# A change to a kernel

A Trainium2 kernel in raw Bass. Each change is traced through the code before it is run; then its result is given, and at the end why.

## The inputs

From the reference program:

~~~python
D_MODEL = 1024
BATCH = 1
SEQ = 512
DEPTH = 1
DEC_BATCH = 8
DEC_SEQ = 4
PAST_LEN = 1024
PAGE_SIZE = 128
D_CONV = D_MODEL // 2
CONV_GROUPS = 8
CONV_W = 3
N_HEADS = 4
HEAD_DK = 64
HEAD_DV = 2 * HEAD_DK
D_ATTN = N_HEADS * HEAD_DV
D_MIX = D_CONV + D_ATTN
D_IN = 3 * D_CONV + 3 * D_ATTN
N_MEM = 256
MEM_HEADS = 4
MEM_DH = D_MODEL // MEM_HEADS
D_FF = 2816
FFN_W = 3
REL_BUCKETS = 32
REL_MAX_EXACT = 16
REL_MAX_DIST = 128
Q_BLOCK = 128
EPS = 1e-6
NEG = -1e30
kernel_name = "hymba_conv_diffattn_decoder_step"
~~~

The reference program's inputs, by name, type and shape:

~~~text
x_prompt: float32 [1, 512, 1024]
x_sample: float32 [8, 4, 1024]
mem_prompt: float32 [1, 256, 1024]
cache_k: float32 [1, 80, 128, 4, 128]
cache_v: float32 [1, 80, 128, 4, 128]
page_table: int32 [8, 8]
state_conv_mix: float32 [1, 8, 2, 512]
state_conv_ffn: float32 [1, 8, 2, 5632]
cache_mem_k: float32 [1, 8, 256, 4, 256]
cache_mem_v: float32 [1, 8, 256, 4, 256]
rel_bias: float32 [32, 4]
norm_mix_w: float32 [1, 1024]
w_in: float32 [1, 1024, 3072]
conv_mix_w: float32 [1, 3, 512]
conv_mix_b: float32 [1, 512]
lambda_q1: float32 [1, 64]
lambda_k1: float32 [1, 64]
lambda_q2: float32 [1, 64]
lambda_k2: float32 [1, 64]
subln_w: float32 [1, 128]
w_out: float32 [1, 1024, 1024]
norm_cross_w: float32 [1, 1024]
norm_mem_w: float32 [1, 1024]
w_cq: float32 [1, 1024, 1024]
w_ckv: float32 [1, 1024, 2048]
w_co: float32 [1, 1024, 1024]
norm_ffn_w: float32 [1, 1024]
w_up: float32 [1, 1024, 5632]
conv_ffn_w: float32 [1, 3, 5632]
conv_ffn_b: float32 [1, 5632]
w_down: float32 [1, 2816, 1024]
norm_final_w: float32 [1024]
~~~

## The kernel

This version passes the check below. Parts that the changes do not touch are left out, as marked.

~~~python
from contextlib import ExitStack
import numpy as np
import concourse.bass as bass
from concourse import mybir
F32 = mybir.dt.float32
F32R = mybir.dt.float32r
I32 = mybir.dt.int32
ALU = mybir.AluOpType
ACT = mybir.ActivationFunctionType
AX = mybir.AxisListType
P = 128
D_MODEL, SEQ, DEC_BATCH, DEC_SEQ, PAST, PAGE = 1024, 512, 8, 4, 1024, 128
D_CONV, HEADS, DK, DV, N_MEM, D_FF, BUCKETS = 512, 4, 64, 128, 256, 2816, 32
MEM_DH = D_MODEL // HEADS
EPS, NEG = 1e-6, -1e30
LAM_INIT = 0.2
KT = D_MODEL // P
CT = D_CONV // P
FT = D_FF // P
HALF_P, HALF_S = SEQ // 2, DEC_BATCH * DEC_SEQ // 2
HALF = HALF_P + HALF_S
TOK = 2 * HALF
BLOCK = [0, P, HALF + HALF_S, HALF + HALF_S + P]
NPAGES = PAST // PAGE
GROUPS, GB = 2, 4
SELF_UNITS = SEQ // P * HEADS
FFN_GROUPS = [range(0, 4), range(4, 8), range(8, 12), range(12, 16), range(16, 22)]
PAIRED = list(range(5, 20, 2))
DIST = 384
W_RING, W_HI_RING = 4, 3
C_PAGE_RING = 8
VEC_ROWS = 5 * KT + 3 * CT + CT + 1
V_MIX, V_CROSS, V_MEM, V_FFN, V_FINAL = 0, KT, 2 * KT, 3 * KT, 4 * KT
V_CW, V_CB, V_SUB = 5 * KT, 5 * KT + 3 * CT, 5 * KT + 4 * CT
def bucket_onehot():
    import math
    m = np.zeros((BUCKETS + 1, DIST), np.float32)
    for col in range(DIST):
        n = col - (P - 1)
        if n < 0:
            m[BUCKETS, col] = 1.0
            continue
        big = 16 + int(np.float32(np.log(np.float32(max(n, 1) / 16.0))) / np.float32(math.log(8.0)) * 16) if n >= 16 else n
        m[min(big, BUCKETS - 1), col] = 1.0
    return m
def row_columns():
    m = np.zeros((P, 5), np.float32)
    for r in range(P):
        if r % 32 < 16:
            m[r, (r % 32) // DEC_SEQ] = 1.0
        else:
            m[r, 4] = 1.0
    return m
OUT_AND_KEYS = [("out", n) for n in range(5)]
OUT_AND_KEYS += [("mem", 0), ("out", 5), ("mem", 1), ("out", 6), ("mem", 2), ("out", 7)]
OUT_AND_KEYS += [("mem", n) for n in range(3, KT)]
LAST_DOWN = f"down{len(FFN_GROUPS) - 1}"
def make_ffn_order():
    order = []
    for g, group in enumerate(FFN_GROUPS):
        for j, i in enumerate(group):
            beside = [(f"down{g - 1}", "add", n) for n in (2 * j, 2 * j + 1)] if g and j < 4 else []
            if i in PAIRED:
                q = PAIRED.index(i)
                order += [("prod", q, r) for r in (1, 2)] + beside[:1] + [("prod", q, r) for r in (5, 6)]
                order += beside[1:] + [("prod", q, r) for r in (7, 3, 4)]
            else:
                order += [("up", "gate", i), ("up", "up", i)] + beside
    return order + [(LAST_DOWN, "add", n) for n in range(KT)]
FFN_ORDER = make_ffn_order()
def make_tiles():
    tiles = []
    def add(phase, kind, i, weight, row0, rows, col):
        tiles.append(dict(phase=phase, kind=kind, i=i, weight=weight, row0=row0, kt=rows // P,
                          col=col, first=all(w["phase"] != phase for w in tiles), n=len(tiles)))
    for h in range(HEADS):
        add("in", "q", h, "w_in", 0, D_MODEL, 3 * D_CONV + h * P)
    for h in range(HEADS):
        add("in", "k", h, "w_in", 0, D_MODEL, 3 * D_CONV + 512 + h * P)
    for h in range(HEADS):
        add("in", "v", h, "w_in", 0, D_MODEL, 3 * D_CONV + 1024 + h * P)
    for c in range(CT):
        for j, kind in ((1, "gc"), (2, "u"), (0, "gb")):
            add("in", kind, c, "w_in", 0, D_MODEL, j * D_CONV + c * P)
    for phase, n in OUT_AND_KEYS:
        add(phase, "add" if phase == "out" else "mem", n, "w_out" if phase == "out" else "w_ckv", 0, D_MODEL, n * P)
    for n in range(KT):
        add("cq", "cq", n, "w_cq", 0, D_MODEL, n * P)
    for n in range(KT, 2 * KT):
        add("mem", "value", n - KT, "w_cv", 0, D_MODEL, 0)
    for n in range(KT):
        add("co", "add", n, "w_co", 0, D_MODEL, n * P)
    for phase, kind, i in FFN_ORDER:
        if phase == "prod":
            continue
        if phase == "up":
            add("up", kind, i, "w_up", 0, D_MODEL, i * P + (D_FF if kind == "up" else 0))
        else:
            group = FFN_GROUPS[int(phase[4:])]
            add(phase, "add", i, "w_down", group[0] * P, len(group) * P, i * P)
    return tiles
TILES = make_tiles()
TILE = {(t["phase"], t["kind"], t["i"]): t["n"] for t in TILES}
FIRST_BY_HALF, AFTER_IN = TILE["in", "gb", 0], TILE["out", "add", 0]
BY_HALF = range(FIRST_BY_HALF, AFTER_IN)
VALUES = range(TILE["mem", "value", 0], TILE["mem", "value", KT - 1] + 1)
FFN_FIRST = TILE[FFN_ORDER[0]]
PRODUCTS = [(q, r) for phase, q, r in FFN_ORDER if phase == "prod"]
BY_ACT, BY_DVE = (1, 5, 6, 4), (2, 7, 3)
ACT_LATER = [i for i in range(len(FFN_GROUPS[0]), FT) if i not in PAIRED and i < FFN_GROUPS[-1][4]]
def make_schedule():
    s = []
    def tile(phase, kind, i):
        s.append(("tile", TILE[phase, kind, i]))
    first, second, third = (TILE["in", "q", h] for h in range(3))
    s += [("apply", "in", 0)] + [("first_split", n, 0, 2) for n in (first, second, third)]
    s += [("part", n, 0) for n in (first, second, third)]
    for k in range(1, KT):
        s.append(("apply", "in", k))
        if k <= 3:
            s.append(("first_split", k - 1, 2, KT))
        s += [("part", n, k) for n in (first, second, third)[:3 if k < 4 else 2]]
    s += [("squares", k, "x") for k in range(KT)] + [("first_split", 3, 0, KT), ("norm", "in")]
    s += [("part", third, k) for k in range(4, KT)]
    tile("in", "q", 0)
    tile("in", "q", 1)
    tile("in", "q", 2)
    s += [("setup_2",), ("bias",)]
    tile("in", "q", 3)
    s += [("near",), ("q_blocks",), ("new_bias",)]
    def keys(g, kq):
        return [("k_score", g, kq, h) for h in range(HEADS)]
    beside = [keys(0, kq) for kq in range(4)]
    beside[3] += [("s_soft", 0), ("s_scale", 0)]
    beside.append([("s_turn", 0)])
    beside += [[("v_out", h - 1), ("s_pv", 0, h - 1)] for h in range(1, HEADS + 1)]
    tiles = [("in", kind, h) for kind in ("k", "v") for h in range(HEADS)] + [("in", "gc", 0)]
    for f, steps in zip(tiles, beside, strict=True):
        tile(*f)
        s.extend(steps)
    s += [("half_tile", TILE["in", "u", 0]), *keys(1, 0), ("s_new", 0), ("s_norm", 0)]
    tile("in", "u", 0)
    s += [("conv", 0, 0), ("conv", 0, 1)]
    units = [(i, h) for i in range(SEQ // P) for h in range(HEADS)]
    behind_scores = {t: [t] for t in range(len(units) + 1)}
    for t, step in ((1, ("conv", 0, 2)), (2, ("mix", 0)), (3, ("mix_lo", 0)), (4, ("s_scale", 1)), (5, ("s_turn", 1)), (6, ("conv", 1, 2)),
                    (8, ("mix", 1)), (8, ("p_lo", 0)), (9, ("mix_lo", 1)),
                    (12, ("conv", 2, 2)), (14, ("mix", 2)), (15, ("mix_lo", 2))):
        behind_scores[t].insert(0, step)
    for t, step in ((10, ("s_out", 0)), (11, ("s_out", 1)), (12, ("p_out", 1)), (15, ("p_out", 2))):
        behind_scores[t].append(step)
    at_end = {1: [("s_rows", 0)] + keys(1, 1), 2: keys(1, 2), 3: keys(1, 3) + [("s_soft", 1)],
              5: [("s_pv", 1, 0), ("conv", 1, 0), ("conv", 1, 1)], 6: [("s_pv", 1, 1)], 7: [("s_pv", 1, 2), ("p_out", 0)],
              8: [("s_pv", 1, 3), ("s_new", 1), ("s_norm", 1)], 9: [("s_rows", 1)],
              10: [("s_lo", 0)], 11: [("s_lo", 1), ("conv", 2, 0), ("conv", 2, 1)], 12: [("p_lo", 1)], 15: [("p_lo", 2)]}
# ... lines 156 to 170 left out
    def split_due():
        while parts_due:
            s.append(("split_hi", parts_due.pop()))
# ... lines 174 to 202 left out
        tile(phase, "add" if phase == "out" else "mem", n)
# ... lines 204 to 222 left out
    behind = [[] for _ in range(12)]
    late = [[] for _ in range(12)]
    scale = {}
    for g in range(GROUPS):
# ... lines 227 to 232 left out
        behind[soft + 1].append(("cs_turn", g))
        late[soft + 1].append(("cs_pv", g, 0))
        behind[soft + 2 + g] += [("cs_pv", g, 1), ("cs_copy", g)]
        late[soft + 2 + g].append(("cs_out", g))
    for j in range(12):
        if j < 8:
            s.append(("c_score", *units[j]))
        if j == 0:
            s.append(("cq_blocks",))
        if j == 8:
            s += behind.pop(8)
            behind.insert(8, [])
        if 1 <= j < 9:
            s.append(("c_turn", *units[j - 1]))
        fill = [("tile", TILE["mem", "value", j])] if j < 8 else [("c_pv", 2 * j - 16)]
        if j == 0:
            s += fill + behind[j]
        else:
            s += behind[j]
            if j < 8:
                s.append(("c_mix", *units[j]))
            if j > 8:
                s.append(("c_pv", 2 * j - 17))
            if j in scale:
                s.append(("cs_scale", scale[j]))
            s += fill + late[j]
            if j in (4, 8):
                s.append(("mv_split", j // 5))
        if j == 0:
            s.append(("c_mix", *units[0]))
    s.append(("c_pv", KT - 1))
    for n in range(KT):
        tile("co", "add", n)
        if n:
            s += [("apply", "up", n - 1), ("squares", n - 1, "x")]
    s += [("apply", "up", KT - 1), ("squares", KT - 1, "x"), ("sum_split", "up")]
    def split_next(n):
        return [("w_hi", n + 2)] if n + 2 < len(TILES) else [], [("w_lo", n + 2)] if n + 2 < len(TILES) else []
    s.append(("pair_load", 0))
    at = 0
    for j, (phase, kind, n) in enumerate(FFN_ORDER):
        if phase == LAST_DOWN:
            break
        if phase == "prod":
            q, r, i = kind, n, PAIRED[kind]
            s.append(("prod", q, r))
            if r == 2:
                s += [("pair_out", q, 1), ("pair_out", q, 2)]
            if r == 6:
                s += [("pair_out", q, 5), ("pair_out", q, 6)]
            if r == 3:
                s += [("pair_out", q, 7), ("pair_out", q, 3), ("up_in", i, 0), ("w_lo", late)]
            if r == 4:
                s += [("taps", i, 0), ("pair_out", q, 4), ("pair_load", q + 1), ("up_in", i, 1), ("taps", i, 1), ("gate", i)]
                s += [("sums", q + 1)] * (i + 2 in PAIRED) + [("act", i)]
            continue
        f = TILE[phase, kind, n]
        hi, lo = split_next(f)
        s.append(("tile", f))
        if phase != "up":
            q = FFN_ORDER[j - 1][1] if FFN_ORDER[j - 1][0] == "prod" else None
            if q is not None and FFN_ORDER[j - 1][2] == 6:
                late = f + 2
                s += hi + [("add", f)]
            else:
                s += hi + lo + [("add", f)]
                if q is not None:
                    s += [("pair_hi", q, 1), ("pair_split", q, 1)]
                if FFN_ORDER[j - 1][0] == "up":
                    i = FFN_ORDER[j - 1][2]
                    if i + 1 in PAIRED:
                        s.append(("pair_split", PAIRED.index(i + 1), 2))
                    s.append(("act", i))
            continue
        i, second = n, kind == "up"
        soon = PAIRED.index(i + 1) if i + 1 in PAIRED else None
        if not second and i == 0:
            s.append(("norm", "up"))
        s += hi + [("up_in", i, int(second))] + lo
        if second and soon is not None:
            s.append(("pair_split", soon, 0))
        if not second and 0 < i <= 4:
            s.append(("blend_lo", i - 1))
        s.append(("taps", i, int(second)))
        if not second and soon is not None:
            s += [("sums", soon)] * (soon == 0) + [("pair_hi", soon, 0), ("pair_hi", soon, 2)]
        if second:
            s.append(("gate", i))
            if i < 4:
                s.append(("blend", i))
            if i < len(FFN_GROUPS[0]) or i not in ACT_LATER:
                s.append(("act", i))
    s += [("half_tile", TILE[LAST_DOWN, "add", n]) for n in range(2)]
    for n in range(KT - 1):
        f = TILE[LAST_DOWN, "add", n]
        hi, lo = split_next(f)
        s += [("tile", f)] + hi + lo + [("add", f)]
        if 0 < n < KT - 1:
            s += [("squares", n - 1, "x"), ("apply", "final", n - 1)]
    s += [("last_half", 0, 0), ("squares", n, "x"), ("apply", "final", n), ("last_half", 0, 1)]
    s += [("last_half", 1, 0), ("final", 0), ("last_half", 1, 1), ("scale", 0), ("final", 1), ("scale", 1)]
    return s
SCHEDULE = make_schedule()
HALVED = {step[1] for step in SCHEDULE if step[0] == "half_tile"}
PARTS = {n: sum(step[:2] == ("part", n) for step in SCHEDULE) for n in range(len(TILES))}
FILLS = {
    "norm": ["S0", "S1"], "bias": ["T0"],
    "v_out": ["T0", "T1"],
    "p_score": ["S0", "S1"], "p_turn": ["T0"],
    "c_score": ["S1"],
    "c_turn": ["T0"],
    "cs_turn": ["S0"],
}
LAST_CUT = (0, HALF, TOK)
Y_PARTS = [(0, 4), (4, 7), (7, KT)]
def number_fills():
    count = dict(S0=0, S1=0, Y0=0, SB=0, T0=0, T1=0)
    out, held = [], {}
    def use(slot):
        count[slot] += 1
        return slot, count[slot] - 1
    for step in SCHEDULE:
        kind = step[0]
        uses = [use(slot) for slot in FILLS.get(kind, [])]
        if kind == "k_score":
            if step[3] == 0:
                held["k"] = use("SB" if step[1] and step[2] else "S0")
            uses = [held["k"]]
        if kind == "s_turn":
            uses = [use(slot) for slot in (("SB", "T0") if step[1] else ("T0", "T1"))]
        if step == ("norm", "in"):
            count["S0"] -= 1
            count["S1"] -= 1
            uses = [use("T0"), use("T1")]
        if kind == "norm" and step[1] == "mem":
            count["S1"] -= 1
# ... lines 369 to 391 left out
        if kind == "cs_pv":
            if step[2] == 0:
                held["cs"] = [use("S0"), use("T1")]
            uses = list(held["cs"])
        if kind == "cs_copy":
            uses = list(held["cs"])
        if kind == "cs_out":
            uses = [*held["cs"], use("T0"), use("T1")]
# ... lines 400 to 404 left out
NUMBERED = number_fills()
PAGE_GROUPS = [(step[1], "k" if step[0] == "k_score" else "v", step[2]) for step in SCHEDULE
               if (step[0] == "k_score" and step[3] == 0) or step[0] == "s_pv"]
PAGE_AREA = [0, 1, 2, 0, 1, 2, 0, 1] + [0, 1] * 4
PAGE_TURN = [PAGE_AREA[:j].count(area) for j, area in enumerate(PAGE_AREA)]
PAGE_LATER = [next((k for k in range(j + 1, len(PAGE_AREA)) if PAGE_AREA[k] == area), None)
              for j, area in enumerate(PAGE_AREA)]
def page_place(n):
    return PAGE_AREA[n // (2 * GB)], n % (2 * GB), PAGE_TURN[n // (2 * GB)]
def self_page(g, cache, kq, b, pg):
    first = PAGE_GROUPS.index((g, cache, kq)) * 2 * GB
    return first + (pg * GB + b if cache == "v" else 2 * b + pg)
def cross_page(g, cache, kt, b):
    return ((g * 2 + (cache == "v")) * 2 + kt) * GB + b
def build(nc, t):
    ctx = ExitStack()
    with ctx:
        sems = {}
        def sem(name):
            if name not in sems:
                sems[name] = ctx.enter_context(nc.semaphore(name))
            return sems[name]
        def sb(name, shape, dtype=F32, stack=ctx, side=None):
            return stack.enter_context(nc.sbuf_tensor(name, shape, dtype, side=side))
        early = ExitStack()
        w_raw = sb("w_raw", [P, W_RING, KT, P], F32, early)
        early.close()
        w_lo = sb("w_lo", [P, W_RING, KT, P], F32R)
        w_hi = sb("w_hi", [P, W_HI_RING, KT, P], F32R)
        x = sb("x", [P, KT, TOK])
# ... lines 435 to 438 left out
        vec = sb("vec", [P, VEC_ROWS])
        fvec = sb("fvec", [P, 8 * FT])
        eps = sb("eps", [P, 1])
        neg_lam = sb("neg_lam", [P, 1])
# ... lines 443 to 457 left out
        def lend(area, start, shape):
            n = int(np.prod(shape))
            v = area[:, start:start + n]
            if len(shape) == 1:
                return v
            names = " ".join(f"d{i}" for i in range(len(shape)))
            return v.rearrange(f"p ({names}) -> p {names}", **{f"d{i}": m for i, m in enumerate(shape)})
        normed = lend(norm_area, 0, (3, TOK))
        square = lend(norm_area, 3 * TOK, (2, TOK))
# ... lines 467 to 534 left out
        CONV = SEQ + 6 * DEC_BATCH
# ... lines 536 to 539 left out
        three = ExitStack()
        f_prefix = sb("f_prefix", [P, 2 * FT, 16], F32, three)
        f_state = sb("f_state", [P, 2 * FT, 18], F32, three)
        up_pad = sb("up_pad", [P, 2, 2, 2 + SEQ + 6 * DEC_BATCH], F32, three)
        conv = sb("conv", [P, 2, 2 + SEQ + 6 * DEC_BATCH], F32, three)
# ... lines 545 to 555 left out
        proj = [ctx.enter_context(nc.psum_tensor(f"proj{i}", [P, 2, 512], F32)) for i in range(2)]
        score = ctx.enter_context(nc.psum_tensor("score", [P, 2, 512], F32))
        bank = {"S0": score[:, 0, :], "S1": score[:, 1, :], "Y0": proj[1][:, 0, :], "SB": proj[1][:, 1, :]}
        THIRD = TILE["in", "q", 2]
        def tile_banks(n):
            return score if n == THIRD else proj[n % 2]
        unit_bank = [proj[0][:, 0, 0:HALF], proj[0][:, 1, 0:HALF], proj[1][:, 0, 0:HALF]]
        for name in ("T0", "T1"):
            bank[name] = ctx.enter_context(nc.psum_tensor(name, [P, 512], F32))[:, :]
# ... lines 565 to 573 left out
        def page(n):
            area, at, _ = page_place(n)
            if area > 0:
                return (pages, more_pages)[area - 1][:, at * HEADS * DV:(at + 1) * HEADS * DV]
            rows = early_pages[at // GB][:, CT:KT, :].rearrange("p a b -> p (a b)")
            return rows[:, at % GB * HEADS * DV:(at % GB + 1) * HEADS * DV]
        def wait_page(eng, n):
            area, at, turn = page_place(n)
            eng.wait_ge(sem(f"slot_landed{area}_{at}"), 16 * (turn + 1))
        def wait_cross_page(eng, n):
            eng.wait_ge(sem(f"slot_landed0_{n % C_PAGE_RING}"), 16 * (PAGE_AREA.count(0) + n // C_PAGE_RING + 1))
        def wait_full(eng, use):
            eng.wait_ge(full[use[0]], use[1] + 1)
        def wait_empty(eng, use):
            if use[1] > 0:
                eng.wait_ge(free[use[0]], use[1])
        def wait_taken(eng, slot, n):
            eng.wait_ge(free[slot], n + 1)
        def wait_tile_out(eng, n):
            if n in VALUES:
                eng.wait_ge(sem("mv_out"), 2 * ((n - VALUES.start) // 4 + 1))
            elif n in BY_HALF:
                eng.wait_ge(part_out, 2 * (n - FIRST_BY_HALF) + 2)
            else:
                gone = sum(len(tiles) for tiles in (BY_HALF, VALUES) if n >= tiles.stop)
                eng.wait_ge(tile_out[n % 2], (n - gone) // 2 + 1)
        def wait_product(eng, q, r):
            eng.wait_ge(part_done, len(BY_HALF) + PRODUCTS.index((q, r)) + 1)
        def wait_pair_out(eng, q, r):
            if r in BY_ACT:
                eng.wait_ge(sem("pair_copied"), len(BY_ACT) * q + BY_ACT.index(r) + 1)
            else:
                eng.wait_ge(part_out, 2 * len(BY_HALF) + len(BY_DVE) * q + BY_DVE.index(r) + 1)
        def wait_pair_lo(eng, q, part):
            eng.wait_ge(sem("pair_lo"), 3 * q + (0, 2, 1).index(part) + 1)
        def wait_up_in(eng, i, j):
            eng.wait_ge(sem("up_in"), 2 * i + 1 + j)
            if i in PAIRED:
                eng.wait_ge(sem("pair_scaled"), 2 * PAIRED.index(i) + j + 1)
            else:
                wait_tile_out(eng, TILE["up", ("gate", "up")[j], i])
        def wait_acts_free(eng, i):
            if i < KT:
                eng.wait_ge(tile_done, TILE["co", "add", KT - 1] + 1)
            else:
                g = next(g for g, group in enumerate(FFN_GROUPS) if i - KT in group)
                eng.wait_ge(tile_done, TILE[f"down{g}", "add", KT - 1] + 1)
        def pair_bank(q, r):
            return "T0" if r == 2 else "T1" if r in (3, 5) else ("S0", "S1")[q % 2]
        def free_dims(ap, start, dims):
            return bass.AP(ap.tensor, ap.offset + start, [list(ap.ap[0])] + [list(d) for d in dims])
        def prompt(ap):
            return free_dims(ap, 0, [(HALF + HALF_S, 2), (1, HALF_P)])
        def samples(ap):
            return ap[:, HALF_P:HALF + HALF_S].rearrange("p (a b q) -> p a b q", a=2, q=DEC_SEQ)
        def prompt_of(banks):
            return free_dims(banks, 0, [(512 + HALF_S, 2), (1, HALF_P)])
        def samples_of(banks):
            return free_dims(banks, HALF_P, [(512 - HALF_P, 2), (DEC_SEQ, GB), (1, DEC_SEQ)])
        def sums_of(u, heads=None):
            area = small[:, 56:64] if u // HEADS % 2 == 0 else small[:, 64:72]
            h = u % HEADS
            return area[:, h:h + 5:4] if heads is None else area[:, 0:heads]
        def halves(ap):
            return ap.rearrange("p (a b) -> p a b", a=2)
        def by_half(ap):
            return ap.rearrange("p (a b) -> p a b", a=2)
        def seqs(ap, lo, hi):
            return ap[:, :, lo:hi].rearrange("p (a b) q -> p a b q", a=2)
        def block_cols(ap, k, i):
            if i < 4:
                return ap[:, k, BLOCK[i]:BLOCK[i] + P]
            return ap[:, k, HALF_P:HALF + HALF_S]
        def head_rows(name, j_step, j0, n):
            return free_dims(bank[name], j0, [(j_step, n), (32, GB), (1, DEC_SEQ)])
        split = {"in": (a_hi, a_lo), "out": (b_hi, b_lo), "mem": (a_hi, a_lo), "cq": (c_hi, c_lo),
                 "co": (a_hi, a_lo), "up": (d_hi, d_lo)}
        for g in range(len(FFN_GROUPS)):
            split[f"down{g}"] = (a_hi, a_lo)
        IN_LAST, OUT_LAST = TILE["in", "gb", CT - 1], TILE["out", "add", KT - 1]
        MEM_FIRST, CQ_LAST, CO_FIRST = TILE["mem", "mem", 0], TILE["cq", "cq", KT - 1], TILE["co", "add", 0]
        norms = [s[1] for s in SCHEDULE if s[0] == "norm"] + ["final"]
        norm_w = {"in": V_MIX, "mem": V_MEM, "cq": V_CROSS, "up": V_FFN, "final": V_FINAL}
        LATE_NORMS = ["mem"]
        use_of = {step: uses for step, uses, _ in NUMBERED}
        latest_at = {step: latest for step, _, latest in NUMBERED}
        attn_parts = {s: n for n, s in enumerate(s for s in SCHEDULE if s[0] in ("s_lo", "p_lo"))}
        LAST = len(TILES) - 1
        block = ctx.enter_context(nc.Block())
        @block.sync
        def _(sp):
            def load_weights(n):
                if n >= len(TILES):
                    return
                w = TILES[n]
                if n >= W_RING:
                    sp.wait_ge(tile_done, n - W_RING + 1)
                if w["kind"] == "value":
                    sp.dma_start(w_raw[:, n % W_RING, :, :], t["w_cv"][w["i"]]).then_inc(w_loaded[n % W_RING], 16)
                    return
                k0 = w["row0"] // P
                sp.dma_start(w_raw[:, n % W_RING, 0:w["kt"], :], t[w["weight"]][w["col"] // P, :, k0:k0 + w["kt"], :]
                             ).then_inc(w_loaded[n % W_RING], 16)
            def load_rows(n, k0, k1, loaded):
                sp.dma_start(w_raw[:, n, k0:k1, :], t["w_in"][TILES[n]["col"] // P, :, k0:k1, :]).then_inc(loaded, 16)
            page_at = {}
            def read_table(g, kq):
                for b in range(GB):
                    for pg in range(2):
                        slot = (4 * g + b) * NPAGES + 2 * kq + pg
                        page_at[g, kq, b, pg] = sp.value_load(page_ids[0:1, slot:slot + 1], min_val=0,
                                                              max_val=t["cache_k"].shape[0] - 1)
# ... lines 686 to 703 left out
            def load_cross(g, cache, kt):
                src = t["cache_mem_k" if cache == "k" else "cache_mem_v"]
                for b in range(GB):
                    n = cross_page(g, cache, kt, b)
                    before = n - C_PAGE_RING
                    if before >= 0:
                        bg, bv, bk = before // 16, before // 8 % 2, before // 4 % 2
                        if not bv:
                            use = use_of["ck_score", bg, bk, 1][0]
                            sp.wait_ge(full[use[0]], use[1] + 1)
# ... lines 714 to 739 left out
            for step, uses, latest in NUMBERED:
                kind, arg = step[0], step[1] if len(step) > 1 else None
                if kind == "tile":
                    load_weights(step[1] + 4)
# ... lines 744 to 759 left out
                if step == ("tile", TILE["in", "q", HEADS - 1]):
                    load_self(*PAGE_GROUPS[2])
                    read_table(0, 3)
                if (kind == "k_score" and step[3] == HEADS - 1) or kind == "s_pv":
                    later = PAGE_LATER[PAGE_GROUPS.index((step[1], "k" if kind == "k_score" else "v", step[2]))]
                    if later is not None:
                        load_self(*PAGE_GROUPS[later])
                        if 4 <= later < 8:
                            read_table(1, later - 4)
                if step == ("s_new", 1):
                    sp.wait_ge(sem("v_pages_read"), 16)
                    sp.dma_start(mem_t, t["mem_prompt"]).then_inc(sem("mem_loaded"), 16)
                if (kind == "ck_score" and step[3] == 0) or kind == "cs_pv":
                    if cross_loads:
                        load_cross(*cross_loads.pop(0))
                if kind == "pair_load" and arg < len(PAIRED):
                    for j, kind_col in enumerate((D_FF, 0)):
                        if arg:
                            wait_product(sp, arg - 1, (2, 3)[j])
                        sp.dma_start(p_raw[:, j, :, :], t["w_up"][(kind_col + PAIRED[arg] * P) // P, :, :, :]
                                     ).then_inc(sem(f"slot_landed1_{j}"), 16)
                if kind == "scale":
                    cols = slice(LAST_CUT[arg], LAST_CUT[arg + 1])
                    for n, (k0, k1) in enumerate(Y_PARTS):
                        sp.wait_ge(sem("y_ready"), 1 + n + len(Y_PARTS) * arg)
                        sp.dma_start(t["out_y"][:, k0:k1, cols], x[:, k0:k1, cols]).then_inc(sem("y_saved"), 16)
        @block.gpsimd
        def _(pool):
# ... lines 788 to 799 left out
            pool.dma_start(row_cols[:, :], t["const_rows"]).then_inc(sem("rows_loaded"), 16)
            for j, name in enumerate(("lambda_q1", "lambda_k1", "lambda_q2", "lambda_k2")):
                ap = t[name]
                pool.dma_start(lams[:, j, :], bass.AP(ap.tensor, ap.offset, [[0, P], [1, DK]])
                               ).then_inc(sem("lams_loaded"), 16)
            def query_rows(h):
                wait_tile_out(pool, TILE["in", "q", h])
                for c in range(2):
                    rows = slice(DK * c, DK * c + DK)
                    lo = 16 * c + 4 * h
                    if h or c:
                        pool.wait_ge(sem("q_rows_ready"), 2 * h + c)
                    pool.tensor_copy(seqs(q_rows[rows, h, :, :], lo, lo + 4), samples(q_t[rows, h, :])
                                     ).then_inc(sem("q_rows_ready"), 1)
# ... lines 814 to 816 left out
            for step, uses, latest in NUMBERED:
                kind, arg = step[0], step[1] if len(step) > 1 else None
                if kind == "bias":
                    sc = t["scratch_bias"]
# ... lines 821 to 835 left out
                if kind == "new_bias":
                    pool.wait_ge(sem("near_ready"), 2)
                    pool.wait_ge(sem("set_up"), 5)
                    for g in range(GROUPS):
                        for b in range(GB):
                            if g or b:
                                pool.wait_ge(sem("new_bias_ready"), GB * g + b)
                            pool.tensor_copy(new_bias[32 * b:32 * b + 32, g, 16 * g + 4 * b:16 * g + 4 * b + 4],
# ... lines 844 to 884 left out
                if kind == "taps":
# ... lines 886 to 891 left out
                    pool.tensor_copy(free_dims(pad, 2 + SEQ, [(6, DEC_BATCH), (1, 2)]),
                                     f_prefix[:, j * FT + i, :].rearrange("p (b w) -> p b w", w=2)
                                     ).then_inc(sem("f_prefix_in"), 1)
                    wait_up_in(pool, i, j)
                    pool.tensor_copy(f_state[:, j * FT + i, :].rearrange("p (b w) -> p b w", w=2),
                                     free_dims(pad, SEQ, [(6, 1 + DEC_BATCH), (1, 2)])
                                     ).then_inc(sem("f_state_ready"), 1)
                    if (i, j) == (FT - 1, 1):
                        pool.wait_ge(sem("f_state_ready"), 2 * FT)
                        pool.dma_start(t["out_conv_ffn"], f_state[:, :, :]).then_inc(sem("f_saved"), 16)
            for name, n in (("k_saved", 16 * HEADS), ("v_saved", 32), ("mix_saved", 16), ("mk_saved", 16),
# ... lines 903 to 905 left out
        def _(pe):
            def values(n):
# ... lines 908 to 911 left out
                for j in range(2):
                    k, cols = 2 * quarter + j, slice(4 * j, 4 * j + 4)
                    w_h, w_l = w_hi[:, n % W_HI_RING, cols, :], w_lo[:, n % W_RING, cols, :]
                    for a, (act, wt) in enumerate(((a_hi, w_h), (a_lo, w_h), (a_hi, w_l))):
                        for rows in range(2):
                            mm = pe.matmul(proj[part][:, rows, :], act[:, k, rows * P:(rows + 1) * P],
# ... lines 918 to 920 left out
            def tile(n, latest, k0, k1):
                w = TILES[n]
                hi, lo = split[w["phase"]]
                if n <= THIRD and k1 <= 2:
                    pe.wait_ge(sem("w_first_lo"), n + 1)
                else:
                    pe.wait_ge(w_lo_ready, n + 1)
                if n == AFTER_IN:
                    wait_tile_out(pe, AFTER_IN - 1)
                elif n == AFTER_IN + 1:
                    pe.wait_ge(part_out, 2 * len(BY_HALF) - 2)
                    wait_taken(pe, "SB", latest["SB"])
                elif n == CO_FIRST + 1:
                    wait_taken(pe, "Y0", latest["Y0"])
                    wait_taken(pe, "SB", latest["SB"])
                elif n >= 2 and n != THIRD:
                    wait_tile_out(pe, n - 2)
                width = HALF if w["phase"] != "mem" else N_MEM
                halves = 2 if w["phase"] != "mem" else 1
                for k in range(k0, k1):
                    if w["first"]:
                        if w["phase"] in ready:
                            pe.wait_ge(ready[w["phase"]], k + 1)
                        elif w["phase"] == "out" and k < CT:
                            pe.wait_ge(sem("mixer_ready"), k + 1)
                        elif w["phase"] == "out" and k == CT:
                            wait_taken(pe, *use_of["p_lo", SEQ // P - 1][0])
                        elif w["phase"] == "co":
                            if k == 0:
                                wait_taken(pe, *use_of["cs_out", GROUPS - 1][2])
                                wait_taken(pe, *use_of["cs_out", GROUPS - 1][3])
                            wait_taken(pe, *use_of["c_pv", k][0])
                        elif w["phase"].startswith("down"):
                            pe.wait_ge(sem("act_ready"), FFN_GROUPS[int(w["phase"][4:])][k] + 1)
                    at = FFN_GROUPS[int(w["phase"][4:])][k] % KT if w["phase"].startswith("down") else k
                    w_h, w_l = w_hi[:, n % W_HI_RING, k, :], w_lo[:, n % W_RING, k, :]
                    for a, (wt, act) in enumerate(((w_h, hi), (w_h, lo), (w_l, hi))):
                        for half in range(halves):
                            mm = pe.matmul(tile_banks(n)[:, half, 0:width], wt,
                                           act[:, at, half * HALF:half * HALF + width], start=(k == 0 and a == 0),
                                           stop=(k == w["kt"] - 1 and a == 2))
                if k1 == w["kt"]:
                    mm.then_inc(tile_done, 1)
            def unit(n, half):
# ... lines 965 to 972 left out
                for k in range(KT):
                    w_h, w_l = w_hi[:, n % W_HI_RING, k, :], w_lo[:, n % W_RING, k, :]
                    pe.matmul(out, w_h, a_hi[:, k, cols], start=(k == 0), stop=False)
                    pe.matmul(out, w_h, a_lo[:, k, cols], start=False, stop=False)
                    mm = pe.matmul(out, w_l, a_hi[:, k, cols], start=False, stop=(k == KT - 1))
                mm.then_inc(tile_done if half else part_done, 1)
            def last_half(half, part):
# ... lines 980 to 986 left out
                for k in range(4) if part == 0 else range(4, kt):
                    w_h, w_l = w_hi[:, LAST % W_HI_RING, k, :], w_lo[:, LAST % W_RING, k, :]
                    at = FFN_GROUPS[-1][k] % KT
                    pe.matmul(out, w_h, hi[:, at, cols], start=(k == 0), stop=False)
# ... lines 991 to 1039 left out
            def turn(use, parts):
                wait_empty(pe, use)
                for src, col in parts:
                    rows = src.shape[0]
                    width = int(np.prod(src.shape[1:]))
                    mm = pe.transpose(bank[use[0]][0:width, col:col + rows], src, ident[0:rows, 0:rows])
                mm.then_inc(full[use[0]], 1)
            for step, uses, latest in NUMBERED:
# ... lines 1048 to 1268 left out
                elif kind == "final":
                    wait_empty(pe, uses[0])
                    wait_pair_out(pe, len(PAIRED) - 1, 4)
                    pe.wait_ge(sem("sums_added"), KT * norms.index("final") + KT - 1)
                    cols = slice(LAST_CUT[arg], LAST_CUT[arg + 1])
# ... lines 1274 to 1278 left out
        def _(act):
            chain = [0]
            squares = [0]
            def done(ins):
                chain[0] += 1
                ins.then_inc(sem("act_step"), 1)
                act.wait_ge(sem("act_step"), chain[0])
            def split_hi(n):
                if n >= len(TILES):
                    return
                kt = TILES[n]["kt"]
                act.wait_ge(w_loaded[n % W_RING], 16 * (n // W_RING + 1))
                if n >= W_HI_RING:
                    act.wait_ge(tile_done, n - W_HI_RING + 1)
                act.activation(w_hi[:, n % W_HI_RING, 0:kt, :], w_raw[:, n % W_RING, 0:kt, :],
                               ACT.Copy).then_inc(w_hi_ready, 1)
            def rstd_of(out, in_, width_scale):
                done(act.activation(out, in_, ACT.Ln, bias=eps[0:out.shape[0], 0:1], scale=width_scale))
                return act.activation(out, out, ACT.Exp, scale=-0.5)
# ... lines 1298 to 1301 left out
            for step, uses, latest in NUMBERED:
# ... lines 1303 to 1317 left out
                elif kind == "squares":
                    q = squares[0]
                    squares[0] += 1
                    if q == KT * norms.index("final"):
                        act.preload_act_table_set("natural_log_exp_and_others")
                        wait_product(act, len(PAIRED) - 1, 4)
                    if q >= 2:
                        act.wait_ge(sem("sums_added"), q - 1)
# ... lines 1326 to 1332 left out
                        wait_tile_out(act, TILE[phase, "add", step[1]])
# ... lines 1334 to 1564 left out
                elif kind == "pair_hi":
# ... lines 1566 to 1572 left out
                    src, dst = (t_raw[:, :, :, :], t_hi[:, :, :, :]) if part == 2 else (p_raw[:, part, :, :], p_hi[:, part, :, :])
                    act.activation(dst, src, ACT.Copy).then_inc(sem("pair_hi"), 1)
                elif kind == "pair_out" and step[2] in BY_ACT:
                    q, r = step[1:]
# ... lines 1577 to 1595 left out
        def _(dve):
            chain = [0]
            squares = [0]
            def done(ins):
                chain[0] += 1
                ins.then_inc(sem("dve_step"), 1)
                dve.wait_ge(sem("dve_step"), chain[0])
            def side(ins):
                chain[0] += 1
                ins.then_inc(sem("dve_step"), 1)
            def settle():
                dve.wait_ge(sem("dve_step"), chain[0])
            def split_lo(n):
                if n >= len(TILES):
                    return
                kt = TILES[n]["kt"]
                dve.wait_ge(w_hi_ready, n + 1)
                dve.tensor_tensor(w_lo[:, n % W_RING, 0:kt, :], w_raw[:, n % W_RING, 0:kt, :],
                                  w_hi[:, n % W_HI_RING, 0:kt, :].bitcast(F32), ALU.subtract).then_inc(w_lo_ready, 1)
            def conv3(pads, outs, cols):
                w = cols[0:3]
                (pp, ps), (op, os) = pads, outs
                side(dve.scalar_tensor_tensor(out=op, in0=by_half(pp[:, 1:1 + SEQ]), scalar=w[1], in1=op,
                                              op0=ALU.mult, op1=ALU.add))
                done(dve.scalar_tensor_tensor(out=os, in0=seqs(ps, 1, 5), scalar=w[1], in1=os,
                                              op0=ALU.mult, op1=ALU.add))
                side(dve.scalar_tensor_tensor(out=op, in0=by_half(pp[:, 2:2 + SEQ]), scalar=w[2], in1=op,
                                              op0=ALU.mult, op1=ALU.add))
                return dve.scalar_tensor_tensor(out=os, in0=seqs(ps, 2, 6), scalar=w[2], in1=os,
                                                op0=ALU.mult, op1=ALU.add)
            for step, uses, latest in NUMBERED:
# ... lines 1627 to 1685 left out
                    def low(k):
                        dve.wait_ge(sem("normed_hi"), KT * m + k + 1)
                        hi, lo = split[arg]
                        dve.tensor_tensor(lo[:, k, cols], normed[:, k % 3, cols], hi[:, k, cols].bitcast(F32),
                                          ALU.subtract).then_inc(ready[arg], 1)
# ... lines 1691 to 1736 left out
                elif kind == "up_in":
# ... lines 1738 to 1753 left out
                    else:
                        n = TILE["up", ("gate", "up")[j], i]
                        dve.wait_ge(tile_done, n + 1)
                        mine, few, taken = prompt_of(proj[n % 2][:, :, :]), samples_of(proj[n % 2][:, :, :]), tile_out[n % 2]
                    dve.tensor_tensor(by_half(pad[:, 2:2 + SEQ]), mine, prompt(rstd), ALU.mult).then_inc(sem("up_in"), 1)
                    dve.tensor_tensor(free_dims(pad, 4 + SEQ, [(6 * GB, 2), (6, GB), (1, DEC_SEQ)]), few, samples(rstd),
                                      ALU.mult).then_inc(taken, 1)
# ... lines 1761 to 1808 left out
                elif kind == "pair_split":
                    q, part = step[1:]
                    dve.wait_ge(sem("pair_hi"), 3 * q + (0, 2, 1).index(part) + 1)
                    dve.wait_ge(sem("sums_made"), q + 1)
                    if part == 2:
# ... lines 1814 to 1910 left out
                elif kind == "s_scale":
                    dve.wait_ge(sem("rows_exp"), arg + 1)
                    done(dve.reciprocal(small[:, 2:3], small[:, 1:2]))
                    done(dve.tensor_tensor(small[:, 3:4], small[:, 2:3], lam_row[:, :], ALU.mult))
                    dve.tensor_scalar(s_sb, s_sb, small[:, 3:4], None, ALU.mult).then_inc(sem("rows_prob"), 1)
                elif kind == "s_turn":
                    for use, rows, a0, n in ((uses[0], P, 0, 8 * GB), (uses[1], 32, 8 * GB, GB)):
# ... lines 1918 to 1943 left out
                elif kind == "p_score":
# ... lines 1945 to 1960 left out
                    else:
                        settle()
                        dve.tensor_scalar(bias, most, -1.0, None, ALU.mult).then_inc(sem("unit_max"), 1)
                elif kind == "p_scale":
                    dve.wait_ge(sem("p_rstd"), arg + 1)
# ... lines 1966 to 2025 left out
                elif kind == "cs_scale":
                    dve.wait_ge(sem("rows_exp"), GROUPS + arg + 1)
                    done(dve.reciprocal(c_small[:, 18:19], c_small[:, 17:18]))
                    dve.tensor_scalar(c_s, c_s, c_small[:, 18:19], None, ALU.mult).then_inc(sem("rows_prob"), 1)
                elif kind == "cs_copy":
                    wait_full(dve, uses[1])
# ... lines 2032 to 2062 left out
_OUTS = [("y", (P, KT, TOK)), ("k", (P, HEADS, TOK)), ("v_prompt", (1, 1, SEQ, HEADS, DV)),
         ("v_sample", (1, DEC_BATCH, DEC_SEQ, HEADS, DV)), ("conv_mix", (P, CT, 18)), ("conv_ffn", (P, 2 * FT, 18)),
         ("mem_k", (P, KT, N_MEM)), ("mem_v", (1, 1, N_MEM, HEADS, MEM_DH))]
def rows(a):
    return np.ascontiguousarray(a.transpose(2, 1, 0)).reshape(a.shape[2], -1)
def returned(got):
    def both(name):
        a = rows(got[name])
        prompt = np.concatenate([a[:HALF_P], a[HALF_P + 2 * HALF_S:]])
        return prompt, np.ascontiguousarray(a[HALF_P:HALF_P + 2 * HALF_S])
    (yp, ys), (kp, ks) = both("y"), both("k")
    mix, ffn = rows(got["conv_mix"]), rows(got["conv_ffn"])
    return (yp.reshape(1, SEQ, D_MODEL), ys.reshape(DEC_BATCH, DEC_SEQ, D_MODEL), kp.reshape(1, 1, SEQ, HEADS, 2 * DK),
            got["v_prompt"], ks.reshape(1, DEC_BATCH, DEC_SEQ, HEADS, 2 * DK), got["v_sample"],
            mix[:2].reshape(1, 1, 2, D_CONV), mix[2:].reshape(1, DEC_BATCH, 2, D_CONV),
            ffn[:2].reshape(1, 1, 2, 2 * D_FF), ffn[2:].reshape(1, DEC_BATCH, 2, 2 * D_FF),
            rows(got["mem_k"]).reshape(1, 1, N_MEM, HEADS, MEM_DH), got["mem_v"])
def columns(*rows):
    return np.concatenate([np.reshape(r, (-1, P)) for r in rows]).T
# ... lines 2082 to 2103 left out
def kernel(**inputs):
# ... lines 2105 to 2112 left out
    for name, a in given.items():
        arrays[f"in_{name}"] = a
        t[name] = nc.dram_tensor(f"in_{name}", a.shape, mybir.dt.from_np(a.dtype), kind="ExternalInput").ap()
    for name, shape in _OUTS:
        t[f"out_{name}"] = nc.dram_tensor(f"out_{name}", shape, F32, kind="ExternalOutput").ap()
    t["scratch_bias"] = nc.dram_tensor("scratch_bias", (HEADS, DIST), F32, kind="Internal").ap()
# ... lines 2119 to 2122 left out
~~~

## The check

Each version is built for the chip and then run in the instruction-level simulator with its race detector on. The run must end, and the outputs must be finite and agree with the reference within bounds. A version can fail by a data race, a semaphore race, a deadlock, NaN or inf, wrong values, a read of memory that it has not written, or a refusal by the build. The simulator fills memory that was never written with NaN and refuses most reads of bytes that still belong to an earlier tile.

## Change 1, to the kernel above

~~~diff
--- before.py
+++ after.py
@@ -25,7 +25,7 @@
 GROUPS, GB = 2, 4
 SELF_UNITS = SEQ // P * HEADS
 FFN_GROUPS = [range(0, 4), range(4, 8), range(8, 12), range(12, 16), range(16, 22)]
-PAIRED = list(range(5, 20, 2))
+PAIRED = list(range(5, 22, 2))
 DIST = 384
 W_RING, W_HI_RING = 4, 3
 C_PAGE_RING = 8
@@ -55,11 +55,15 @@
 OUT_AND_KEYS += [("mem", 0), ("out", 5), ("mem", 1), ("out", 6), ("mem", 2), ("out", 7)]
 OUT_AND_KEYS += [("mem", n) for n in range(3, KT)]
 LAST_DOWN = f"down{len(FFN_GROUPS) - 1}"
+def beside_of(i):
+    g = next(g for g, group in enumerate(FFN_GROUPS) if i in group)
+    j = i - FFN_GROUPS[g][0]
+    return [(f"down{g - 1}", "add", n) for n in (2 * j, 2 * j + 1)] if g and j < 4 else []
 def make_ffn_order():
     order = []
-    for g, group in enumerate(FFN_GROUPS):
-        for j, i in enumerate(group):
-            beside = [(f"down{g - 1}", "add", n) for n in (2 * j, 2 * j + 1)] if g and j < 4 else []
+    for group in FFN_GROUPS:
+        for i in group:
+            beside = beside_of(i)
             if i in PAIRED:
                 q = PAIRED.index(i)
                 order += [("prod", q, r) for r in (1, 2)] + beside[:1] + [("prod", q, r) for r in (5, 6)]
@@ -107,7 +111,6 @@
 FFN_FIRST = TILE[FFN_ORDER[0]]
 PRODUCTS = [(q, r) for phase, q, r in FFN_ORDER if phase == "prod"]
 BY_ACT, BY_DVE = (1, 5, 6, 4), (2, 7, 3)
-ACT_LATER = [i for i in range(len(FFN_GROUPS[0]), FT) if i not in PAIRED and i < FFN_GROUPS[-1][4]]
 def make_schedule():
     s = []
     def tile(phase, kind, i):
@@ -278,10 +281,12 @@
             s.append(("prod", q, r))
             if r == 2:
                 s += [("pair_out", q, 1), ("pair_out", q, 2)]
+                if not beside_of(i):
+                    s += [("pair_hi", q, 1), ("pair_split", q, 1)]
             if r == 6:
                 s += [("pair_out", q, 5), ("pair_out", q, 6)]
             if r == 3:
-                s += [("pair_out", q, 7), ("pair_out", q, 3), ("up_in", i, 0), ("w_lo", late)]
+                s += [("pair_out", q, 7), ("pair_out", q, 3), ("up_in", i, 0)] + [("w_lo", late)] * bool(beside_of(i))
             if r == 4:
                 s += [("taps", i, 0), ("pair_out", q, 4), ("pair_load", q + 1), ("up_in", i, 1), ("taps", i, 1), ("gate", i)]
                 s += [("sums", q + 1)] * (i + 2 in PAIRED) + [("act", i)]
@@ -320,7 +325,9 @@
             s.append(("gate", i))
             if i < 4:
                 s.append(("blend", i))
-            if i < len(FFN_GROUPS[0]) or i not in ACT_LATER:
+            if not beside_of(i):
+                if soon is not None:
+                    s.append(("pair_split", soon, 2))
                 s.append(("act", i))
     s += [("half_tile", TILE[LAST_DOWN, "add", n]) for n in range(2)]
     for n in range(KT - 1):
~~~

### Trace

1. Hunks in order.
   - `PAIRED` goes from 5..19 odd (8 entries) to 5..21 odd (9). This touches `p_raw`, `p_hi`, `t_raw`, banks S0/S1/T0/T1, `part_done`, `part_out`, `pair_copied`, `pair_lo`, `pair_hi` and `pair_scaled`.
   - `beside_of(i)` is new, and `make_ffn_order` calls it.
   - `ACT_LATER` is removed.
   - After product r=2 with no beside tile, `pair_hi` and `pair_split` of part 1 are emitted. After r=3, `w_lo late` appears only where beside tiles exist.
   - In the unpaired branch, `not beside_of(i)` replaces the `ACT_LATER` test and may emit `pair_split soon 2`.

2. `beside_of` values. For i=0..3, g=0 gives []. For i=4, g=1 and j=0 give down0 add 0,1. For i=19, g=4 and j=3 give down3 add 6,7. For i=20 and 21, j=4 and 5 give []. These equal the old inline expression, so the order differs only at i=21.

3. Does each act step still come exactly once? Old `ACT_LATER` was 4,6,..,18, so 0..3 and 20,21 acted at once. In the new code the unpaired i with no beside tiles are 0..3 and 20. For 0..3, `soon` is None (4 is not paired), so nothing is added. Even 4..18 still act after the first down tile, where `FFN_ORDER[j - 1][0] == "up"`. Act 21 comes from the r=4 branch. `act_ready` therefore still rises in order 0..21.

4. Weight splits. Let A be the tile down3 add 6. Then A+1 is add 7, A+2 is gate 20, A+3 is up 20, and A+4 is down4 add 0. At i=19, tile A issues hi and lo of A+2. Tile A+1 issues hi of A+3 and sets `late = A+3`, and r=3 issues `w_lo A+3`. Tile A+2 issues hi/lo of A+4, and tile A+3 issues hi/lo of A+5. At i=21 `late` would still be A+3. Would a second split shift `w_lo_ready`? `* bool(beside_of(i))` is 0, which closes it. Tile A+4 then issues A+6. Each n is split once, in order.

5. Rings and banks for tiles. Two tiles vanish, so every later n drops by 2. `n % 2` is unchanged, and `n % W_RING` and `n % W_HI_RING` are computed from n everywhere printed. The half tiles A+4 and A+5 wait through `wait_tile_out(pe, n - 2)` on A+2 and A+3, which `up_in` of 20 releases with `.then_inc(taken, 1)`. `load_weights(step[1] + 4)` still covers consecutive n.

6. Steps of pair q=8.
   - Does anything load it? At i=19, r=4, `("pair_load", 8)` runs because `arg < len(PAIRED)` is 8<9. Its waits are products (7,2) and (7,3), which PE issues without needing this load. At i=21, `pair_load 9` fails 9<9 and does nothing.
   - `sums 8` is emitted at i=19 since 21 is in `PAIRED`.
   - Gate 20 emits `pair_hi 8 0` and `pair_hi 8 2`. Up 20 emits `pair_split 8 0` and, after `gate 20`, `pair_split 8 2`. Without that last step `pair_lo` would miss a count; the new `if soon is not None` supplies it.
   - Product r=2 is followed by `pair_hi 8 1` and `pair_split 8 1`. The order 0,2,1 matches `3 * q + (0, 2, 1).index(part) + 1`: values 25, 26, 27.

7. Could pair 8 deadlock? PE issues products 1,2,5,6,7,3,4. ACT runs `pair_out 1` and then `pair_hi 1`; DVE runs `pair_out 2` and then `pair_split 1`. Of this pair's products, `pair_out 1` and `pair_out 2` need only products 1 and 2. Those come before product 5, the next on PE. In earlier pairs part 1 is also split only after products 1 and 2 and before 5, so products 1 and 2 do not consume part 1. No cycle appears.

8. Did the removed tiles between products 2 and 5, and 6 and 7, protect a bank? The order is S0: 1,6,7,4; T0: 2; T1: 5,3. In an earlier pair the tile between 6 and 7 waits on `w_lo_ready`, met by an earlier split, and on an older `tile_out`. Neither follows `pair_out 6`. Such a tile could not have ordered the copy before the next product. The reuse must rest on waits in `product`, which is left out and unaltered.

9. Counters. `PRODUCTS` has 63 entries. `part_done` for (8,4) is 12+63=75. `BY_DVE` waits reach 24+27=51, and `pair_copied` reaches 36. The printed formulas use `PAIRED.index`, `PRODUCTS.index` and `len(PAIRED) - 1`. Whether a left-out line of `last_half` or its reader counts `part_done` with a constant cannot be told.

10. The final stage. The last pair's bank moves from S1 (q=7) to S0 (q=8). `final` waits `wait_pair_out(pe, len(PAIRED) - 1, 4)`, the last ACT copy of pair 8, and `wait_product(act, len(PAIRED) - 1, 4)` guards `squares` likewise. Does T1, read by DVE for product 3, stay safe? `up_in 21` precedes `act 21`, and down4 needs `act_ready` 22 at k=5, so the pair's reads are finished long before `final`.

11. Activation slots. Act 20 and 21 write slots 4 and 5 of the `at % KT` layout, last held by 12 and 13. `wait_acts_free` gives group 3 for both: `tile_done` up to down3 add 7, which runs at i=19 ahead of both acts. The half tiles follow all products on PE and nothing earlier on PE needs them.

12. The halo and state copies. `taps 21` still runs j=0 then j=1 after `up_in`, so `(i, j) == (FT - 1, 1)` fires once and `f_state_ready` totals 44. `wait_up_in` for 21 now takes the `pair_scaled` path: 17 and 18. `up_pad` follows an unpaired-then-paired sequence, as 18 then 19 does, with its explicit waits keyed by i. Weight columns for 21 are `21 * P` and `D_FF + 21 * P`, within 5632. No new buffer is allocated.

13. Weighing. No step yields a fault. The riskiest new access is the split of part 2 of pair 8 and its use in products with no down tiles between. It is closed by the added `pair_split soon 2`, the count in `wait_pair_lo`, and the ordered `pair_hi`. The residual risk is a fixed count in left-out lines. The forecast is that it passes.

Verdict before the run: it passes the check (chance of passing: 88 in 100).

### Result

The version passed the check. It also gave the right result on a Trainium2 chip.

## Why change 1 passed

A near version deadlocked:

~~~text
DeadlockException: Deadlock detected!
simulate(): machine quiescent with 5 timeline(s) still parked — deadlock:
  Core 0: PE is stuck at I-8691 (EventSemaphore, just before kernel.py:1036): pair_lo (Sem204) is 25 and must be >= 26. Everything found on this core that adds to it has run; DVE I-12692 (TensorTensor, kernel.py:1817) is the last in program order.
  Core 0: PL is stuck at I-1814 (EventSemaphore, just before kernel.py:896): up_in (Sem189) is 42 and must be >= 43. DVE I-12717 (TensorTensor, kernel.py:1758) would add 1, but comes 5 instructions after I-12709, where DVE is stuck; 1 more instruction would add to it.
[cut]
~~~

From that version to this one:

~~~diff
--- before.py
+++ after.py
@@ -56,9 +56,13 @@
 OUT_AND_KEYS += [("mem", n) for n in range(3, KT)]
 LAST_DOWN = f"down{len(FFN_GROUPS) - 1}"
+def beside_of(i):
+    g = next(g for g, group in enumerate(FFN_GROUPS) if i in group)
+    j = i - FFN_GROUPS[g][0]
+    return [(f"down{g - 1}", "add", n) for n in (2 * j, 2 * j + 1)] if g and j < 4 else []
 def make_ffn_order():
     order = []
-    for g, group in enumerate(FFN_GROUPS):
-        for j, i in enumerate(group):
-            beside = [(f"down{g - 1}", "add", n) for n in (2 * j, 2 * j + 1)] if g and j < 4 else []
+    for group in FFN_GROUPS:
+        for i in group:
+            beside = beside_of(i)
             if i in PAIRED:
                 q = PAIRED.index(i)
@@ -108,5 +112,4 @@
 PRODUCTS = [(q, r) for phase, q, r in FFN_ORDER if phase == "prod"]
 BY_ACT, BY_DVE = (1, 5, 6, 4), (2, 7, 3)
-ACT_LATER = [i for i in range(len(FFN_GROUPS[0]), FT) if i not in PAIRED and i < FFN_GROUPS[-1][4]]
 def make_schedule():
     s = []
@@ -279,8 +282,10 @@
             if r == 2:
                 s += [("pair_out", q, 1), ("pair_out", q, 2)]
+                if not beside_of(i):
+                    s += [("pair_hi", q, 1), ("pair_split", q, 1)]
             if r == 6:
                 s += [("pair_out", q, 5), ("pair_out", q, 6)]
             if r == 3:
-                s += [("pair_out", q, 7), ("pair_out", q, 3), ("up_in", i, 0), ("w_lo", late)]
+                s += [("pair_out", q, 7), ("pair_out", q, 3), ("up_in", i, 0)] + [("w_lo", late)] * bool(beside_of(i))
             if r == 4:
                 s += [("taps", i, 0), ("pair_out", q, 4), ("pair_load", q + 1), ("up_in", i, 1), ("taps", i, 1), ("gate", i)]
@@ -321,5 +326,7 @@
             if i < 4:
                 s.append(("blend", i))
-            if i < len(FFN_GROUPS[0]) or i not in ACT_LATER:
+            if not beside_of(i):
+                if soon is not None:
+                    s.append(("pair_split", soon, 2))
                 s.append(("act", i))
     s += [("half_tile", TILE[LAST_DOWN, "add", n]) for n in range(2)]
~~~

The fragile place is the last pair, q=8, for i=21. Its group position is 5, so no `down` tile runs beside it, nor beside unpaired i=20.

The rule comes from the code: each pair must raise `pair_lo` three times, in the order 0, 2, 1, because `wait_pair_lo` waits for `3 * q + (0, 2, 1).index(part) + 1`. For q=8 the values are 25, 26 and 27.

In the near version both later splits hung on a `down` tile: part 2 on the first one after an `up` tile, part 1 on the one after product 2. Only `("pair_split", soon, 0)` was unconditional beside `up` 20. The message shows exactly that: `pair_lo` is 25, must be 26, and every instruction adding to it has run. The Pool wait for `up_in` 43, which is `2 * 21 + 1`, is likely a consequence.

Here `s.append(("pair_split", soon, 2))` under `if not beside_of(i)` supplies 26. `s += [("pair_hi", q, 1), ("pair_split", q, 1)]` after product 2 supplies 27.

`[("w_lo", late)] * bool(beside_of(i))` keeps a stale `late` from splitting up 20's tile again and adding an extra count to `w_lo_ready`. That fault and the lack of 27 were not run on their own.

In the passing kernel PAIRED ended at 19, and both 18 and 19 had `down` tiles.

The trace in hindsight. The forecast was right. Step 6 decided it: it named the missing count without `pair_split 8 2` and gave 25, 26, 27, which the near run confirms at 25 against 26. Step 4 closed the repeated split through `late`, and step 7 the position of part 1.

Step 9 has false numbers. `BY_HALF` runs from `TILE["in", "gb", 0]`, which is 14, to `AFTER_IN`, which is 24, so it has 10 tiles and not 12. The wait for product (8,4) is therefore 10+63=73 and not 75, and the `BY_DVE` waits reach 20+27=47 and not 51. The verdict does not change, since the code computes both from `len(BY_HALF)`.

Step 8 rested on the left-out `product`. The pass settles in the simulator step 9's doubt about a fixed count in unseen lines; the right result on the chip agrees.

To carry over. When a list of pipelined items is extended into a region where a neighbouring kind of step no longer occurs, list every step that was emitted only beside that neighbour and count each item's semaphore increments in their required order. Check also that a variable set beside the neighbour is not reused stale.
